# A change to a kernel

A Trainium2 kernel in raw Bass. Each change is traced through the code before it is run; then its result is given, and at the end why.

## The inputs

From the reference program:

~~~python
D_MODEL = 1024
BATCH = 1
SEQ = 512
DEPTH = 2
D_FF = 2816
HEAD_DIM = 64
DA_HEADS = 4
DA_QK = 32
MLA_HEADS = 6
MLA_Q_RANK = 256
MLA_KV_RANK = 128
MLA_NOPE = 64
MLA_ROPE = 32
ROPE_THETA = 10000.0
NSA_HEADS = 6
NSA_KV_HEADS = 2
NSA_GROUP = NSA_HEADS // NSA_KV_HEADS
NSA_CMP_LEN = 32
NSA_CMP_STRIDE = 16
NSA_CMP_HIDDEN = 128
NSA_SLC_LEN = 64
NSA_TOPN = 16
NSA_WINDOW = 512
FORCE_BONUS = 100.0
Q_BLOCK = 128
SLC_Q_BLOCK = 64
NEG_INF = -1e30
RMS_EPS = 1e-6
MIX_WIDTH = (DA_HEADS + MLA_HEADS + NSA_HEADS) * HEAD_DIM
IN_SPLITS = (
    DA_HEADS * 2 * DA_QK,
    DA_HEADS * 2 * DA_QK,
    DA_HEADS * HEAD_DIM,
    MLA_Q_RANK,
    MLA_KV_RANK,
    MLA_ROPE,
    NSA_HEADS * HEAD_DIM,
    NSA_KV_HEADS * HEAD_DIM,
    NSA_KV_HEADS * HEAD_DIM,
    NSA_KV_HEADS * HEAD_DIM,
    NSA_KV_HEADS * HEAD_DIM,
    NSA_KV_HEADS * HEAD_DIM,
    NSA_KV_HEADS * HEAD_DIM,
    3 * NSA_HEADS,
)
D_IN = sum(IN_SPLITS)
_drawn_inputs = setup_inputs
def setup_inputs(seed: int = 0) -> dict:
    key = jax.random.key(seed)
    k = jax.random.split(key, 24)
    def nrm(kk, shape, scale):
        return jax.random.normal(kk, shape, jnp.float32) * scale
    D, F, L = D_MODEL, D_FF, DEPTH
    return {
        "x": nrm(k[0], (BATCH, SEQ, D), 1.0),
        "c": nrm(k[1], (BATCH, D), 1.0),
        "ada_w": nrm(k[2], (L, D, 9 * D), 0.5 * D ** -0.5),
        "ada_b": nrm(k[3], (L, 9 * D), 0.02),
        "norm_ffn1": 1.0 + nrm(k[4], (L, D), 0.01),
        "norm_mix": 1.0 + nrm(k[5], (L, D), 0.01),
        "norm_ffn2": 1.0 + nrm(k[6], (L, D), 0.01),
        "ffn1_w_in": nrm(k[7], (L, D, 2 * F), D ** -0.5),
        "ffn1_w_out": nrm(k[8], (L, F, D), F ** -0.5),
        "ffn2_w_in": nrm(k[9], (L, D, 2 * F), D ** -0.5),
        "ffn2_w_out": nrm(k[10], (L, F, D), F ** -0.5),
        "w_in": nrm(k[11], (L, D, D_IN), D ** -0.5),
        "w_out": nrm(k[12], (L, MIX_WIDTH, D), MIX_WIDTH ** -0.5),
        "da_lambda": nrm(k[13], (L, 4, DA_QK), 0.1),
        "da_subln": 1.0 + nrm(k[14], (L, 2 * DA_QK), 0.01),
        "mla_q_norm": 1.0 + nrm(k[15], (L, MLA_Q_RANK), 0.01),
        "mla_kv_norm": 1.0 + nrm(k[16], (L, MLA_KV_RANK), 0.01),
        "mla_w_uq": nrm(k[17], (L, MLA_Q_RANK, MLA_HEADS * (MLA_NOPE + MLA_ROPE)), MLA_Q_RANK ** -0.5),
        "mla_w_ukv": nrm(k[18], (L, MLA_KV_RANK, MLA_HEADS * (MLA_NOPE + HEAD_DIM)), MLA_KV_RANK ** -0.5),
        "nsa_cmp_pos": nrm(k[19], (L, 2, NSA_CMP_LEN, HEAD_DIM), 0.1),
        "nsa_cmp_w1": nrm(k[20], (L, 2, NSA_CMP_LEN * HEAD_DIM, NSA_CMP_HIDDEN), (NSA_CMP_LEN * HEAD_DIM) ** -0.5),
        "nsa_cmp_w2": nrm(k[21], (L, 2, NSA_CMP_HIDDEN, HEAD_DIM), NSA_CMP_HIDDEN ** -0.5),
        "final_norm": 1.0 + nrm(k[22], (D,), 0.01),
    }
def setup_inputs(seed=0):
    import zlib
    import numpy as np
    out = dict(_drawn_inputs(seed))
    spreads = {}
    factors = {'norm_ffn1': 8.0,
     'norm_mix': 8.0,
     'norm_ffn2': 8.0,
     'da_lambda': 25.524,
     'da_subln': 64.0,
     'mla_q_norm': 8.0,
     'mla_kv_norm': 8.0,
     'nsa_cmp_pos': 6.064,
     'final_norm': 31.521}
    for name, (base, spread) in spreads.items():
        noise = np.random.default_rng([zlib.crc32(name.encode()), seed]).standard_normal(out[name].shape)
        drawn = base * np.exp(spread * noise) if base else spread * noise
        out[name] = __import__('jax').numpy.asarray(drawn.astype(out[name].dtype))
    for name, factor in factors.items():
        out[name] = (out[name] * factor).astype(out[name].dtype)
    return out
~~~

## The kernel

This version passes the check below. Parts that the changes do not touch are left out, as marked.

~~~python
from contextlib import ExitStack
import concourse.bass as bass
from concourse import mybir
F32 = mybir.dt.float32
F32R = mybir.dt.float32r
BF16 = mybir.dt.bfloat16
ACT = mybir.ActivationFunctionType
ALU = mybir.AluOpType
AX = mybir.AxisListType
P = 128
D = 1024
T = 512
L = 2
# ... lines 14 to 16 left out
QT = T // P
# ... lines 18 to 23 left out
DA_H, DA_QK, MLA_H, NSA_H, HD = 4, 32, 6, 6, 64
MLA_QR, MLA_KVR, MLA_ROPE = 256, 128, 32
NC, NCP = 31, 32
CMP_LEN, CMP_STRIDE = 32, 16
# ... lines 28 to 31 left out
FFN_UNITS = FFN_IN + FFN_OUT
MIX_IN, MIX_UP, MIX_OUT = 19, 3, KT
MIX0 = FFN_UNITS
# ... lines 35 to 38 left out
PC = 3
NM = 9 * KT
PIECES = NM // PC
FIRST = 6
# ... lines 43 to 45 left out
CHUNK = PC * P
IN_TILES = ["cq0", "cq1", "ckv", "krg", "aq0", "aq1", "ak0", "ak1", "av0", "av1",
            "nq0", "kc", "vc", "nq1", "nq2", "ks", "kw", "vs", "vw"]
UP0 = 10
UNIT_OF = {n: (i if i < UP0 else i + MIX_UP) for i, n in enumerate(IN_TILES)}
JOBS = [("cq0", 0, "AV"), ("cq1", 1, "AV"), ("ckv", 2, "AV"), ("krg", 3, "AV"), ("aq0", 4, "A"),
# ... lines 52 to 63 left out
BANK = {n: b for n, b, _ in JOBS}
JOB = {n: i for i, (n, _, _) in enumerate(JOBS)}
def reads(name, engine):
    return sum(engine in r for _, _, r in JOBS[:JOB[name] + 1])
COUNTED = [n for n, _, _ in JOBS
           if n not in IN_TILES and n[:2] != "uq" and n not in ("ukv1", "ukv3", "ukv5")]
# ... lines 70 to 72 left out
    return same[-1] if same else None
class Group:
# ... lines 75 to 82 stand in the diff
S_STEPS = NSA.s0 + NSA.n
T_STEPS = NSA.t0 + NSA.n
O_HEADS = MLA_H + DA_H + NSA_H
HEAD0 = {"da": 0, "mla": DA_H, "nsa": DA_H + MLA_H}
VOWN = 135
def build(nc, a, out):
    with ExitStack() as ctx:
# ... lines 90 to 100 left out
        def sb(name, shape, dt=F32):
            t = at(name, place[0], shape, dt)
            place[0] = where[name][1]
            return t
        def sem(name):
            return ctx.enter_context(nc.semaphore(name))
# ... lines 107 to 159 left out
        probT = [sb(f"probT{i}", [P, QT, P]) for i in range(3)]
# ... lines 161 to 165 left out
        ada_start = at("ada_start", where["mix"][1], [P, FIRST, KT, CHUNK])
# ... lines 167 to 178 left out
        av = sb("av", [P, QT, DA_H * HD])
# ... lines 180 to 183 left out
        nk = sb("nk", [HD + 2, 2, 2, T])
        nv = sb("nv", [P, 2, QT, P])
        kc2 = sb("kc2", [P, 2, 2, T + 2 * CMP_STRIDE])
        cw1 = sb("cw1", [P, 2, 16 * P])
        pcT = at("pcT", where["cw1"][0], [96, 2, T])
        assert place[0] <= where["ao"][0]
        nvt = sb("nvt", [P, T])
        cw2 = sb("cw2", [P, 2, HD])
        cposh = sb("cposh", [P, 2])
        chid = sb("chid", [P, 2, 2 * NC])
        kcmp = sb("kcmp", [HD + 2, 2, NC])
        vpad = sb("vpad", [96, 2, 3 * HD])
        sce = sb("sce", [P, NSA_H, NCP])
        scp = sb("scp", [P, 2, NSA_H, NCP])
        sc6 = sb("sc6", [P, 4, NSA_H])
        assert place[0] <= limit, place[0] - limit
        bank = [ctx.enter_context(nc.psum_tensor(f"bank{i}", [P, T], F32)) for i in range(8)]
# ... lines 201 to 208 left out
        ada_landed = sem("ada_landed")
        start_landed = [sem(f"start_landed{i}") for i in range(FIRST)]
# ... lines 211 to 216 stand in the diff
        unit_done = sem("unit_done")
        silu_ready = sem("silu_ready")
# ... lines 219 to 239 left out
        job_done = sem("job_done")
# ... lines 241 to 243 left out
        read_v = sem("read_v")
        own_v = sem("own_v")
# ... lines 246 to 248 left out
        ao_done = sem("ao_done")
# ... lines 250 to 263 left out
        o_copied = sem("o_copied")
# ... lines 265 to 271 left out
        RA, RV = reads(JOBS[-1][0], "A"), reads(JOBS[-1][0], "V")
        block = ctx.enter_context(nc.Block())
        def settled(eng):
            eng.sem_inc(passed, 1)
        @block.sync
        def _(sp):
            sp.dma_start(craw[:, :], a["c"]).then_inc(c_landed, 16)
            for k in range(KT):
                sp.dma_start(x[:, k, :], a["x"][:, k, :]).then_inc(x_landed, 16)
            for dst, src in [(ada_bias[:, :], "ada_b"), (gains[:, :, :, :], "gains"),
                             (fgain[:, :], "fgain"), (small[:, :, :], "small"), (coef[:, :, :], "coef"),
                             (lamw[:, :, :, :], "lam"), (ident[:, :], "ident"), (halves[:, :], "halves"),
# ... lines 284 to 290 stand in the diff
                sp.wait_ge(lo_ready, l * UNITS + u + 1)
                sp.dma_start(raw[u0 % RAW][:, 0:width],
                             src[bass.ds(l * n_src + v, 1), :, :].rearrange("o p c -> p (o c)")
                             ).then_inc(raw_landed[u0 % RAW], 16)
            def stream(l, u0, src, n_src, width, v0=0):
                n = n_src - v0
                with sp.Fori(0, n // RAW) as it:
# ... lines 298 to 312 left out
            for k in range(KT):
                sp.wait_ge(out_ready, k + 1)
                sp.dma_start(out[:, k, :], mix[:, k, :]).then_inc(out_written, 16)
            sp.wait_ge(out_written, 16 * KT)
        @block.gpsimd
        def _(pool):
# ... lines 319 to 328 left out
            def squares(n, piece=None):
                for m in range(1, ADDS + 1):
                    if piece is not None and m < ADDS:
# ... lines 332 to 335 left out
                    if m > 1:
# ... lines 337 to 345 stand in the diff
                with pool.Fori(0, IN_PIECES + 1) as j:
                    ada(l * PIECES + j)
                squares(l * 3 + 1, l * PIECES + IN_PIECES + 1)
                pool.wait_ge(unit_done, l * UNITS + MIX0 + SPLIT)
                settled(pool)
                for r in (0, HD):
                    pool.dma_start(aq[r + DA_QK:r + DA_QK + 2, :, :], a["da_q_rows"]).then_inc(rows_landed, 16)
# ... lines 353 to 368 stand in the diff
                squares(l * 3 + 3, l * PIECES + PIECES - FIRST + 1)
        @block.tensor
        def _(pe):
            def block3(dst, slot, b, r_hi, r_lo, first, last, cols=P):
                hi = w_hi[slot][:, b * P:b * P + cols]
                lo = w_lo[slot][:, b * P:b * P + cols]
                pe.matmul(dst, hi, r_hi, start=first, stop=False)
                pe.matmul(dst, hi, r_lo, start=False, stop=False)
# ... lines 377 to 379 left out
            def column_sums(steps):
                pe.wait_ge(acc_step, steps)
# ... lines 382 to 385 left out
            def norm(n):
# ... lines 387 to 395 left out
                for i in range(QT):
                    pe.wait_ge(diag_ready, n * QT + i + 1)
# ... lines 398 to 456 left out
            def job(l, name):
                before = earlier(name)
                if before:
                    if "A" in JOBS[JOB[before]][2]:
                        pe.wait_ge(read_a, l * RA + reads(before, "A"))
                    if "V" in JOBS[JOB[before]][2]:
                        pe.wait_ge(read_v, l * RV + reads(before, "V"))
# ... lines 464 to 486 left out
            def turn_values(l, name, src, rows, width):
                d = job(l, name)
                settled(pe)
                for i in range(QT):
# ... lines 491 to 498 stand in the diff
                        s = g.per * t + j
                        if g.kind == "mla":
                            q_op, k_op = mq[0:96, h, i * P:n], mk[0:96, h, 0:n]
                        elif g.kind == "da":
                            r = slice(HD * j, HD * j + DA_QK + 2)
# ... lines 504 to 532 stand in the diff
                    for j in range(i + 1):
                        if g.kind == "mla":
                            v_op = mv[:, j, h * HD:(h + 1) * HD]
                        elif g.kind == "da":
# ... lines 537 to 554 stand in the diff
                pe.wait_ge(start_landed[p], 16)
                for k in range(KT):
                    mm = pe.matmul(bank[p // 2][0:1, 0:CHUNK], cond[:, k:k + 1], ada_start[:, p, k, :],
# ... lines 558 to 571 left out
            with pe.Fori(0, L) as l:
# ... lines 573 to 578 left out
                def latent_sums(name, parts):
                    d = job(l, name)
                    for n, j in enumerate(parts):
                        pe.wait_ge(read_a, l * RA + reads(("cq0", "cq1", "ckv")[j], "A"))
# ... lines 583 to 588 left out
                pe.wait_ge(read_a, l * RA + reads("krg", "A"))
# ... lines 590 to 593 left out
                def latent_values(h):
                    pe.wait_ge(read_a, l * RA + reads(f"ukv{h}", "A"))
# ... lines 596 to 612 left out
                for j in range(2):
                    pe.wait_ge(read_a, l * RA + reads(f"av{j}", "A"))
# ... lines 615 to 625 stand in the diff
                    d = job(l, f"ast{j}")
# ... lines 627 to 633 stand in the diff
                d = job(l, "cmph")
                for c in range(2):
                    for n in range(16):
                        mm = pe.matmul(d[:, c * P:c * P + 2 * (NC + 2)].rearrange("p (g n) -> p g n", g=2),
                                       cw1[:, c, n * P:(n + 1) * P],
                                       kc2[:, c, :, 2 * n:2 * n + CMP_STRIDE * (NC + 1) + 1:CMP_STRIDE],
                                       start=(n == 0), stop=(n == 15))
# ... lines 641 to 646 stand in the diff
                    mm = pe.matmul(d[0:NC, P + gg * HD:P + (gg + 1) * HD], chid[:, 1, gg * NC:(gg + 1) * NC],
                                   cw2[:, 1, :], start=True, stop=True)
                mm.then_inc(job_done, 1)
                in_tile(l, "ks")
                pe.wait_ge(read_a, l * RA + reads("cmpo", "A"))
                pe.wait_ge(ao_done, l * 2 + 2)
                for i in range(QT):
# ... lines 654 to 659 left out
                def turn_compressed(i):
                    pe.wait_ge(sc_ready, l * QT + 1 + i)
# ... lines 662 to 671 left out
                pe.wait_ge(read_a, l * RA + reads("vs", "A"))
# ... lines 673 to 676 left out
                pe.wait_ge(read_a, l * RA + reads("vw", "A"))
# ... lines 678 to 684 stand in the diff
                    pe.wait_ge(resid_ready, (l * 3 + 1) * KT + m + 1)
# ... lines 686 to 694 left out
        def job_ready(eng, l, name):
            if name in IN_TILES:
                eng.wait_ge(unit_done, l * UNITS + MIX0 + UNIT_OF[name] + 1 + SPLIT)
            elif name in ("ukv1", "ukv3", "ukv5"):
                eng.wait_ge(unit_done, l * UNITS + MIX0 + UP0 + int(name[3]) // 2 + 1 + SPLIT)
# ... lines 700 to 708 left out
        def _(act):
            def half(l, u, turn=0, per=0):
# ... lines 711 to 714 left out
                act.activation(w_hi[u % SPLIT][:, 0:w], raw[u % RAW][:, 0:w], ACT.Copy).then_inc(hi_ready, 1)
# ... lines 716 to 732 left out
            def square(l, p, m, turn=0, per=0):
                act.wait_ge(resid_ready, (l * 3 + p) * KT + turn * per + m + 1 + 3)
                act.wait_ge(ssq_ready, (l * 3 + p + 1) * ADDS + turn * per + m - 2)
                src = x[:, m, :] if not per else x[:, bass.ds(turn * per + m, 1), :].rearrange("p o t -> p (o t)")
                act.activation(sqb[m % 3][:, :], src, ACT.Square).then_inc(sq_ready, 1)
            def ffn(l, q, base):
                def tile(f, turn=0, per=0):
# ... lines 740 to 744 left out
                    dst = act_hi[:, f, :] if not per else \
                        act_hi[:, bass.ds(turn * per + f, 1), :].rearrange("p o t -> p (o t)")
                    act.activation(dst, wb[f % 2][:, :], ACT.Copy).then_inc(act_hi_ready, 1)
# ... lines 748 to 764 left out
                with act.Fori(0, 2) as turn:
                    for m in range(3):
# ... lines 767 to 774 stand in the diff
                        s = g.s0 + g.per * t + j
                        act.wait_ge(max_ready, l * S_STEPS + s + 1)
# ... lines 777 to 807 stand in the diff
            act.wait_ge(c_landed, 16)
# ... lines 809 to 814 left out
            for p in range(FIRST // 2):
                act.wait_ge(row_done, p + 1)
# ... lines 817 to 823 stand in the diff
                half(l, 0)
# ... lines 825 to 828 left out
                def next_half(name):
                    half(l, MIX0 + UNIT_OF[name] + 2)
                for j, name in enumerate(("cq0", "cq1", "ckv")):
# ... lines 832 to 836 left out
                act.activation(glog[64:82, :], bank[3][64:82, :], ACT.Copy).then_inc(read_a, 1)
                def differential(name):
                    job_ready(act, l, name)
                    dst, sc = (aq, float(DA_QK ** -0.5)) if name[1] == "q" else (ak, 1.0)
# ... lines 841 to 844 left out
                def latent_half(j):
                    act.wait_ge(latf_ready, l * 3 + j + 1)
                    act.activation(lat_hi[:, j, :], mix[:, j, :], ACT.Copy).then_inc(lat_hi_ready, 1)
# ... lines 848 to 866 left out
                for name in ("av0", "av1"):
                    next_half(name)
                    job_ready(act, l, name)
                    act.activation(avt[int(name[2])], bank[BANK[name]][:, :], ACT.Copy).then_inc(read_a, 1)
                for h in range(MLA_H):
                    job_ready(act, l, f"ukv{h}")
                    act.activation(mq[0:HD, h, :], bank[h % 2][0:HD, :], ACT.Copy,
                                   scale=float(96 ** -0.5)).then_inc(read_a, 1)
                    if h >= 2:
                        job_ready(act, l, f"mvT{h - 2}")
                    act.activation(mvt[h % 2][HD:P, :], bank[2 + h % 2][HD:P, :], ACT.Copy)
# ... lines 878 to 885 stand in the diff
                def queries(name):
                    next_half(name)
                    job_ready(act, l, name)
                    h, src = 2 * int(name[2]), bank[BANK[name]]
                    act.activation(nq[0:HD, h, :], src[0:HD, :], ACT.Copy, scale=float(HD ** -0.5))
                    act.activation(nq[0:HD, h + 1, :], src[HD:P, :], ACT.Copy, scale=float(HD ** -0.5)
                                   ).then_inc(read_a, 1)
                queries("nq0")
# ... lines 894 to 926 left out
                def compressed_exp(i):
                    act.wait_ge(read_v, l * RV + reads(f"sc{i}", "V"))
                    act.activation(scp[:, i % 2, :, :], sce[:, :, :], ACT.Exp).then_inc(sc_exp, 1)
                def compressed_turned(i):
                    job_ready(act, l, f"pcT{i}")
                    act.activation(pcT[:, :, i * P:(i + 1) * P],
                                   bank[BANK[f"pcT{i}"]][0:96, 0:2 * P].rearrange("p (g q) -> p g q", g=2),
                                   ACT.Copy).then_inc(read_a, 1)
                def values(name):
                    job_ready(act, l, name)
                    act.activation(nvt[:, :], bank[BANK[name]][:, :], ACT.Copy).then_inc(read_a, 1)
# ... lines 938 to 949 left out
                values("vw")
                compressed_turned(2)
                compressed_turned(3)
                def pairs(t):
                    if t < 5:
                        mix_half(l, t)
                    if t % 16 == 4 and t > 16:
# ... lines 957 to 963 stand in the diff
                    u = MIX0 + MIX_IN + MIX_UP + m + 2
# ... lines 965 to 973 left out
        def _(dve):
            own = [0]
            def low(l, u, turn=0, per=0):
                w = unit_width(u)
                dve.wait_ge(hi_ready, l * UNITS + turn * per + u + 1)
                dve.tensor_tensor(w_lo[u % SPLIT][:, 0:w], raw[u % RAW][:, 0:w],
                                  w_hi[u % SPLIT][:, 0:w].bitcast(F32), ALU.subtract).then_inc(lo_ready, 1)
# ... lines 981 to 988 left out
            def norm(l, n):
                scale = (3 * n + 1) * KT
                dve.wait_ge(mods_ready, l * PIECES + FIRST + (PIECES - FIRST if n else 0))
# ... lines 992 to 1014 left out
            def gate(l, p, factor):
                g = (3 * p + 2) * KT
                dve.wait_ge(mods_ready, l * PIECES + FIRST + {0: 2, 1: PIECES - FIRST, 2: PIECES - FIRST}[p])
# ... lines 1018 to 1021 left out
            def ada_steps(src, steps, acc=None):
                acc = ada_acc[:, :] if acc is None else acc
                for k in range(KT):
                    if k == 0:
                        dve.tensor_scalar(acc, src[:, 0, :], cond[:, 0:1], None, ALU.mult).then_inc(acc_step, 1)
                    else:
                        dve.wait_ge(acc_step, steps + k)
# ... lines 1029 to 1033 left out
            def modulations(piece, column):
                dve.wait_ge(colsum_done, piece + 1)
                if isinstance(piece, int):
                    dst, bias = mods[:, column:column + PC], ada_bias[:, piece * PC:(piece + 1) * PC]
                else:
                    dst, bias = mods[:, bass.ds(column, PC)], ada_bias[:, bass.ds(piece * PC, PC)]
                dve.tensor_tensor(dst, ada_bank[:, 0:PC], bias, ALU.add).then_inc(mods_ready, 1)
            def ffn(l, q, base):
# ... lines 1042 to 1067 left out
                def out_tile(m, turn=0, per=0):
# ... lines 1069 to 1080 left out
                    if per:
                        modulations(piece + FIRST, turn * (per * PC) + m * PC
                                    + ((IN_PIECES + FIRST) * PC if q == 0 else 0))
# ... lines 1084 to 1088 left out
            def mine(ins):
                own[0] += 1
# ... lines 1091 to 1098 stand in the diff
                        s = g.s0 + g.per * t + j
# ... lines 1100 to 1106 stand in the diff
                    c = s % 8
                    dve.wait_ge(exp_done, l * S_STEPS + s + g.per)
                    mine(dve.reciprocal(row_inv[:, c:c + g.per], row_sum[:, c:c + g.per]))
                    wait_mine(l)
                    p = prob[s % 4][:, 0:n]
                    if g.kind == "mla":
                        dve.tensor_scalar(p, p, row_inv[:, c:c + 1], None, ALU.mult).then_inc(p_ready, 1)
                    elif g.kind == "nsa":
                        gi = (b + 1) * NSA_H + h
                        dve.tensor_scalar(p, p, row_inv[:, c:c + 1], gates[:, i, gi:gi + 1], ALU.mult, ALU.mult
                                          ).then_inc(p_ready, 1)
                    else:
                        p2 = prob[(s + 1) % 4][:, 0:n]
                        mine(dve.tensor_scalar(p2, p2, row_inv[:, c + 1:c + 2],
                                               neg_lam[:, bass.ds(l, 1)], ALU.mult, ALU.mult))
# ... lines 1122 to 1135 stand in the diff
                                  ).then_inc(mix_ready, 1)
            def start_steps(n):
                dve.wait_ge(start_landed[2 * n], 16)
                ada_steps(ada_start[:, 2 * n, :, :], n * KT, start_acc[n])
# ... lines 1140 to 1146 left out
            dve.tensor_copy(mask_b[:, :], mix[:, 0, 0:P]).then_inc(setup_v, 1)
            dve.tensor_copy(cmask_b[:, :, :].rearrange("p (a i) n -> p a (i n)", a=2), mix[:, 1:3, 0:2 * NSA_H * NCP]
# ... lines 1149 to 1160 stand in the diff
            dve.wait_ge(x_landed, 16 * KT)
            with dve.Fori(0, L) as l:
                own[0] = 0
                low(l, 0)
                low(l, 1)
# ... lines 1166 to 1168 left out
                def next_low(name):
                    low(l, MIX0 + UNIT_OF[name] + 2)
# ... lines 1171 to 1175 left out
                dve.wait_ge(read_a, l * RA + reads("stq", "A"))
# ... lines 1177 to 1181 left out
                dve.wait_ge(read_a, l * RA + reads("stkv", "A"))
# ... lines 1183 to 1192 left out
                ins.then_inc(read_v, 4)
# ... lines 1194 to 1203 left out
                ins.then_inc(read_v, 1)
                next_low("av0")
                dve.wait_ge(read_a, l * RA + reads("gT", "A"))
# ... lines 1207 to 1210 left out
                def turned_latent(h):
                    job_ready(dve, l, f"mvT{h}")
                    dve.tensor_copy(mv[:, :, h * HD:(h + 1) * HD],
                                    bank[BANK[f"mvT{h}"]][:, 0:QT * HD].rearrange("p (i d) -> p i d", d=HD)
                                    ).then_inc(read_v, 1)
                for h in range(MLA_H):
                    job_ready(dve, l, f"ukv{h}")
                    dve.wait_ge(read_v, l * RV + (reads(f"uq{h - 1}", "V") if h else reads("krg", "V")))
                    dve.tensor_tensor(rt1[64:96, :], bank[h % 2][64:96, :], rope[64:96, :], ALU.mult)
                    mine(dve.tensor_tensor(rt2[64:96, :], bank[h % 2][96:128, :], rope[96:128, :], ALU.mult))
                    wait_mine(l)
# ... lines 1222 to 1243 stand in the diff
                                           dagain[:, bass.ds(l, 1)], ALU.is_le, ALU.mult))
                    wait_mine(l)
# ... lines 1246 to 1264 stand in the diff
                    for g in range(2):
                        ins = dve.tensor_copy(nk[0:HD, int(name == "kw"), g, :],
                                              bank[BANK[name]][g * HD:(g + 1) * HD, :])
                    ins.then_inc(read_v, 1)
                def compressed(i):
                    job_ready(dve, l, f"sc{i}")
                    scores = bank[BANK[f"sc{i}"]][:, 0:NSA_H * NCP].rearrange("p (h n) -> p h n", n=NCP)
# ... lines 1272 to 1274 left out
                    if i:
                        dve.wait_ge(sc_exp, l * QT + i)
                    dve.tensor_tensor(sce[:, :, :], scores,
                                      sc6[:, 0, :].unsqueeze(2).to_broadcast([P, NSA_H, NCP]), ALU.subtract
                                      ).then_inc(read_v, 1)
                    dve.wait_ge(sc_exp, l * QT + i + 1)
# ... lines 1281 to 1298 left out
                next_low("vw")
                for b, name in enumerate(("vsT", "vwT")):
                    job_ready(dve, l, name)
                    dve.tensor_copy(nv[:, b, :, :], bank[BANK[name]][:, :].rearrange("p (i d) -> p i d", d=P)
                                    ).then_inc(read_v, 1)
                def pairs(t):
                    if 1 <= t < 6:
# ... lines 1306 to 1312 stand in the diff
                    u = MIX0 + MIX_IN + MIX_UP + m
                    if m < KT - 1:
                        low(l, u + 2)
                    residual(l, 1, m, unit_done, l * UNITS + u + 1 + SPLIT)
                    if m == KT - 1:
                        low(l, u + 2)
# ... lines 1319 to 1340 left out
def kernel(**inputs):
# ... lines 1342 to 1384 left out
    uq = v["mla_w_uq"].reshape(L, 2, P, MLA_H, 96)
    uq = np.concatenate([uq, uq[..., 80:], uq[..., 64:80]], axis=4)
# ... lines 1387 to 1394 left out
    pos = np.zeros((L, P, 2, 2, CMP_STRIDE, 2), np.float32)
    pos[..., 0] = v["nsa_cmp_pos"].reshape(L, 2, 16, P).transpose(0, 3, 1, 2)[:, :, :, None, :]
# ... lines 1397 to 1435 left out
~~~

## The check

Each version is built for the chip and then run in the instruction-level simulator with its race detector on. The run must end, and the outputs must be finite and agree with the reference within bounds. A version can fail by a data race, a semaphore race, a deadlock, NaN or inf, wrong values, a read of memory that it has not written, or a refusal by the build. The simulator fills memory that was never written with NaN and refuses most reads of bytes that still belong to an earlier tile.

## Change 1, to the kernel above

~~~diff
--- before.py
+++ after.py
@@ -75,8 +75,21 @@
     def __init__(self, kind, heads, per_value, branches, s0, t0, o0, ahead):
         self.kind, self.heads, self.per, self.branches = kind, heads, per_value, branches
         self.s0, self.t0, self.o0, self.ahead = s0, t0, o0, ahead
-        self.steps = [(h, i, b) for h in range(heads) for i in range(QT) for b in range(branches)]
+        self.steps = [(h, i, b) for h in range(heads) for i in reversed(range(QT)) for b in range(branches)]
         self.n = len(self.steps)
+def chain(groups):
+    return [(g, t) for g in groups for t in range(g.n)]
+def ahead_of(steps, p, less=0):
+    start = steps[0][0]
+    due = []
+    for q in range(start.ahead, len(steps)):
+        g, t = steps[q]
+        lead = g.ahead - less
+        if less and g is not start and t == 1:
+            lead += 1
+        if q - lead == p:
+            due.append(steps[q])
+    return due
 MLA = Group("mla", MLA_H, 1, 1, 0, 0, 0, 3)
 DA = Group("da", DA_H, 2, 1, MLA.n, MLA.n, MLA_H, 2)
 NSA = Group("nsa", NSA_H, 1, 2, MLA.n + 2 * DA.n, MLA.n + DA.n, MLA_H + DA_H, 3)
@@ -211,6 +224,7 @@
         row_done = sem("row_done")
         row_copied = sem("row_copied")
         rows_landed = sem("rows_landed")
+        cmp_landed = sem("cmp_landed")
         nrows_landed = sem("nrows_landed")
         hi_ready = sem("hi_ready")
         lo_ready = sem("lo_ready")
@@ -284,7 +298,9 @@
                              (rope[:, :], "rope"), (valid[:, :], "valid"), (mix[:, 0, 0:P], "mask"),
                              (mix[:, 1:3, 0:2 * NSA_H * NCP], "cmask")]:
                 sp.dma_start(dst, a[src]).then_inc(const_landed, 16)
-            sp.wait_ge(start_landed[3], 16)
+            for p in range(2, FIRST):
+                sp.wait_ge(start_landed[p - 2], 16)
+                sp.dma_start(ada_start[:, p, :, :], a["ada_w"][p, :, :, :]).then_inc(start_landed[p], 16)
             def load(l, u0, src, n_src, width, u_in, j=None):
                 u = u0 if j is None else u0 + j
                 v = u_in if j is None else u_in + j
@@ -337,9 +353,7 @@
                         pool.wait_ge(ssq_ready, n * ADDS + m - 1)
                     pool.tensor_tensor(ssq[:, :], sqb[0][:, :] if m == 1 else ssq[:, :], sqb[m % 3][:, :],
                                        ALU.add).then_inc(ssq_ready, 1)
-            for p in range(FIRST):
-                if p >= 2:
-                    pool.wait_ge(start_landed[p - 2], 16)
+            for p in range(2):
                 pool.dma_start(ada_start[:, p, :, :], a["ada_w"][p, :, :, :]).then_inc(start_landed[p], 16)
             squares(0)
             with pool.Fori(0, L) as l:
@@ -353,16 +367,18 @@
                     pool.dma_start(ak[r + DA_QK:r + DA_QK + 2, :, :], a["da_k_rows"]).then_inc(rows_landed, 16)
                 pool.wait_ge(pv_done, l * T_STEPS + MLA.n + DA.n)
                 settled(pool)
-                for dst, src in [(cw1[:, :, :], "cmp_w1"), (cw2[:, :, :], "cmp_w2"), (kc2[:, :, :, T:T + 2 * CMP_STRIDE].rearrange("p a g t -> p (a g) t"), "cmp_pos")]:
-                    if src == "cmp_w2":
-                        pool.wait_ge(ao_done, l * 2 + 2)
-                        settled(pool)
+                pos = kc2[:, :, :, T:T + 2 * CMP_STRIDE].rearrange("p a g t -> p (a g) t")
+                for dst, src in [(cw1[:, :, :], "cmp_w1"), (pos, "cmp_pos")]:
                     pool.dma_start(dst, a[src][bass.ds(l, 1), :, :, :].rearrange("o p a b -> p (o a) b")
-                                   ).then_inc(nrows_landed, 16)
+                                   ).then_inc(cmp_landed, 16)
                 for dst, src in [(nq[HD:HD + 2, :, :], a["nsa_q_rows"]),
-                                 (nk[HD:HD + 2, :, :, :].rearrange("p a b t -> p (a b) t"), a["nsa_k_rows"]),
-                                 (kcmp[HD:HD + 2, :, :], a["cmp_k_rows"])]:
+                                 (nk[HD:HD + 2, :, :, :].rearrange("p a b t -> p (a b) t"), a["nsa_k_rows"])]:
                     pool.dma_start(dst, src).then_inc(nrows_landed, 16)
+                pool.wait_ge(ao_done, l * 2 + 2)
+                settled(pool)
+                pool.dma_start(cw2[:, :, :], a["cmp_w2"][bass.ds(l, 1), :, :, :].rearrange("o p a b -> p (o a) b")
+                               ).then_inc(nrows_landed, 16)
+                pool.dma_start(kcmp[HD:HD + 2, :, :], a["cmp_k_rows"]).then_inc(nrows_landed, 16)
                 pool.memset(vpad[:, :, :], 0.0).then_inc(pool_ready, 1)
                 squares(l * 3 + 2)
                 ada(l * PIECES + PIECES - FIRST)
@@ -491,8 +507,9 @@
                     mm = pe.transpose(d[:, i * width:(i + 1) * width], src[rows, i * P:(i + 1) * P],
                                       ident[rows, rows])
                 mm.then_inc(job_done, 1)
-            def attention(l, g):
-                def scores(t):
+            def attention(l, groups, before_turns=None):
+                start, steps = groups[0], chain(groups)
+                def scores(g, t):
                     h, i, b = g.steps[t]
                     n = (i + 1) * P
                     for j in range(g.per):
@@ -504,29 +521,30 @@
                             q_op, k_op = aq[r, h, i * P:n], ak[r, h, 0:n]
                         else:
                             q_op, k_op = nq[:, h, i * P:n], nk[:, b, h // 3, 0:n]
-                        if s >= 4:
+                        if g.s0 + s - start.s0 >= 4:
                             pe.wait_ge(exp_done, l * S_STEPS + g.s0 + s - 3)
                         d = bank[(g.s0 + s) % 4]
                         pe.matmul(d[:, 0:n], q_op, k_op, start=True, stop=False)
                         pe.matmul(d[:, i * P:n], ident_b[:, :], mask_b[:, :], start=False,
                                   stop=True).then_inc(s_ready, 1)
-                def turn(t):
+                def turn(g, t):
                     h, i, b = g.steps[t]
                     pe.wait_ge(p_ready, l * T_STEPS + g.t0 + t + 1)
-                    if t >= 2:
+                    p = g.t0 + t - start.t0
+                    if p >= 2:
                         pe.wait_ge(pt_ready, l * T_STEPS + g.t0 + t - 1)
                     src = prob[(g.s0 + g.per * t) % 4]
                     for j in range(i + 1):
-                        mm = pe.transpose(bank[4 + t % 2][:, j * P:(j + 1) * P], src[:, j * P:(j + 1) * P],
+                        mm = pe.transpose(bank[4 + p % 2][:, j * P:(j + 1) * P], src[:, j * P:(j + 1) * P],
                                           ident[:, :])
                     mm.then_inc(t_done, 1)
-                def values(t):
+                def values(g, t):
                     h, i, b = g.steps[t]
                     pe.wait_ge(pt_ready, l * T_STEPS + g.t0 + t + 1)
                     o = g.o0 + h
-                    if i == 0 and b == 0 and h >= 2:
+                    if i == QT - 1 and b == 0 and o - start.o0 >= 2:
                         pe.wait_ge(o_copied, l * O_HEADS + o - 1)
-                    d = bank[6 + h % 2][0:HD, i * P:(i + 1) * P]
+                    d = bank[6 + (o - start.o0) % 2][0:HD, i * P:(i + 1) * P]
                     if g.kind == "nsa" and b == 0:
                         pe.matmul(d, vpad[:, h // 3, (h % 3) * HD:(h % 3 + 1) * HD],
                                   pcT[:, h // 3, i * P:(i + 1) * P], start=True, stop=False)
@@ -537,18 +555,20 @@
                             v_op = av[:, j, h * HD:(h + 1) * HD]
                         else:
                             v_op = nv[:, b, j, (h // 3) * HD:(h // 3 + 1) * HD]
-                        mm = pe.matmul(d, v_op, probT[t % 3][:, j, :], start=(j == 0 and g.kind != "nsa"),
+                        mm = pe.matmul(d, v_op, probT[(g.t0 + t - start.t0) % 3][:, j, :], start=(j == 0 and g.kind != "nsa"),
                                        stop=(j == i and b == g.branches - 1))
                     mm.then_inc(pv_done, 1)
-                for t in range(g.ahead):
-                    scores(t)
-                for t in range(g.n):
-                    turn(t)
-                    if t + g.ahead < g.n:
-                        scores(t + g.ahead)
-                    if t:
-                        values(t - 1)
-                values(g.n - 1)
+                for t in range(start.ahead):
+                    scores(start, t)
+                if before_turns:
+                    before_turns()
+                for p, step in enumerate(steps):
+                    turn(*step)
+                    for due in ahead_of(steps, p):
+                        scores(*due)
+                    if p:
+                        values(*steps[p - 1])
+                values(*steps[-1])
             pe.wait_ge(pool_ready, 2)
             pe.wait_ge(setup_a, 1)
             for p in range(1, FIRST, 2):
@@ -615,11 +635,9 @@
                     turn_values(l, f"avT{j}", avt[j], slice(0, 128), P)
                 latent_values(MLA_H - 1)
                 pe.wait_ge(read_a, l * RA + reads(f"mvT{MLA_H - 1}", "A"))
-                pe.wait_ge(read_v, l * RV + reads(f"mvT{MLA_H - 1}", "V"))
-                attention(l, MLA)
+                pe.wait_ge(read_v, l * RV + reads(f"uq{MLA_H - 1}", "V"))
                 pe.wait_ge(rows_landed, l * 64 + 64)
-                pe.wait_ge(o_copied, l * O_HEADS + MLA_H)
-                attention(l, DA)
+                attention(l, (MLA, DA), lambda: pe.wait_ge(read_v, l * RV + reads(f"mvT{MLA_H - 1}", "V")))
                 in_tile(l, "nq0")
                 for j in range(2):
                     pe.wait_ge(osq_ready, l * 2 + 1 + j)
@@ -627,7 +645,7 @@
                     pe.matmul(d[:, :], halves[:, :], prob[j][:, :], start=True, stop=True).then_inc(job_done, 1)
                 for name in ("kc", "vc", "nq1"):
                     in_tile(l, name)
-                pe.wait_ge(nrows_landed, l * 96 + 96)
+                pe.wait_ge(cmp_landed, l * 32 + 32)
                 pe.wait_ge(o_copied, l * O_HEADS + MLA_H + DA_H)
                 pe.wait_ge(read_v, l * RV + reads("kc", "V"))
                 pe.wait_ge(read_a, l * RA + reads("vc", "A"))
@@ -641,6 +659,7 @@
                 mm.then_inc(job_done, 1)
                 in_tile(l, "nq2")
                 pe.wait_ge(read_a, l * RA + reads("cmph", "A"))
+                pe.wait_ge(nrows_landed, l * 64 + 64)
                 d = job(l, "cmpo")
                 pe.matmul(d[0:HD, 0:2 * NC], cw2[:, 0, :], chid[:, 0, :], start=True, stop=True)
                 for gg in range(2):
@@ -678,7 +697,7 @@
                 turn_values(l, "vwT", nvt, slice(0, 128), P)
                 pe.wait_ge(read_a, l * RA + RA)
                 pe.wait_ge(read_v, l * RV + RV)
-                attention(l, NSA)
+                attention(l, (NSA,))
                 for m in range(KT):
                     u = MIX0 + MIX_IN + MIX_UP + m
                     unit_wait(l, u)
@@ -767,8 +786,9 @@
                         out_tile(m, turn, 3)
                 out_tile(6)
                 out_tile(7)
-            def attention(l, g, between=None):
-                def exps(t):
+            def attention(l, groups, between=None):
+                start, steps = groups[0], chain(groups)
+                def exps(g, t):
                     h, i, b = g.steps[t]
                     n = (i + 1) * P
                     for j in range(g.per):
@@ -777,31 +797,35 @@
                         act.activation(prob[s % 4][:, 0:n], bank[s % 4][:, 0:n], ACT.Exp,
                                        bias=neg_max[:, s % 8:s % 8 + 1], accum_out=row_sum[:, s % 8:s % 8 + 1]
                                        ).then_inc(exp_done, 1)
-                def copy_turned(t):
+                def copy_turned(g, t):
                     h, i, b = g.steps[t]
                     act.wait_ge(t_done, l * T_STEPS + g.t0 + t + 1)
-                    if t >= 3:
+                    p = g.t0 + t - start.t0
+                    if p >= 3:
                         act.wait_ge(pv_done, l * T_STEPS + g.t0 + t - 2)
-                    act.activation(probT[t % 3][:, 0:i + 1, :], bank[4 + t % 2][:, 0:(i + 1) * P].rearrange(
+                    act.activation(probT[p % 3][:, 0:i + 1, :], bank[4 + p % 2][:, 0:(i + 1) * P].rearrange(
                         "p (j q) -> p j q", q=P), ACT.Copy).then_inc(pt_ready, 1)
-                def copy_out(h):
+                def copy_out(g, h):
                     act.wait_ge(pv_done, l * T_STEPS + g.t0 + (h + 1) * QT * g.branches)
                     n = HEAD0[g.kind] + h
                     dst = ao[(h % 2) * HD:(h % 2 + 1) * HD, h // 2, :] if g.kind == "da" else \
                         mix[(n % 2) * HD:(n % 2 + 1) * HD, n // 2, :]
-                    act.activation(dst, bank[6 + h % 2][0:HD, :], ACT.Copy).then_inc(o_copied, 1)
-                per_head = QT * g.branches
-                for t in range(g.ahead):
-                    exps(t)
-                for t in range(g.n):
-                    copy_turned(t)
-                    if t + g.ahead < g.n:
-                        exps(t + g.ahead)
-                    if t % per_head == 2 and t > per_head:
-                        copy_out(t // per_head - 1)
+                    act.activation(dst, bank[6 + (g.o0 + h - start.o0) % 2][0:HD, :], ACT.Copy).then_inc(o_copied, 1)
+                for t in range(start.ahead):
+                    exps(start, t)
+                former = None
+                for p, (g, t) in enumerate(steps):
+                    copy_turned(g, t)
+                    for due in ahead_of(steps, p):
+                        exps(*due)
+                    per_head = QT * g.branches
+                    if t % per_head == 2:
+                        if former:
+                            copy_out(*former)
+                        former = (g, t // per_head)
                     if between:
-                        between(t)
-                copy_out(g.heads - 1)
+                        between(p)
+                copy_out(*former)
             def mix_half(l, k):
                 act.activation(h_hi[:, k, :], mix[:, k, :], ACT.Copy).then_inc(mix_hi_ready, 1)
             act.wait_ge(pool_ready, 3)
@@ -817,7 +841,7 @@
                 if p:
                     act.wait_ge(colsum_done, 2 * p)
                 act.activation(start_row, bank[p][0:1, 0:CHUNK], ACT.Copy).then_inc(row_copied, 1)
-                if p == 1:
+                if p == 0:
                     act.wait_ge(setup_v, 4)
                     act.activation(lexp[:, :, :], lsum[:, :, :], ACT.Exp).then_inc(setup_a, 1)
             with act.Fori(0, L) as l:
@@ -878,8 +902,7 @@
                     act.activation(mk[0:HD, h, :], bank[2 + h % 2][0:HD, :], ACT.Copy).then_inc(read_a, 1)
                     if h % 2 == 1:
                         half(l, MIX0 + UP0 + h // 2 + 2)
-                attention(l, MLA)
-                attention(l, DA)
+                attention(l, (MLA, DA))
                 for j in range(2):
                     act.wait_ge(clamped, l * 2 + j + 1)
                     act.activation(prob[j][:, :], prob[j][:, :], ACT.Square, scale=1.0 / SUB).then_inc(osq_ready, 1)
@@ -957,7 +980,7 @@
                         k = 5 + t // 16 - 1
                         act.wait_ge(o_copied, l * O_HEADS + NSA.o0 + 2 * (t // 16))
                         mix_half(l, k)
-                attention(l, NSA, pairs)
+                attention(l, (NSA,), pairs)
                 act.wait_ge(o_copied, l * O_HEADS + O_HEADS)
                 mix_half(l, 7)
                 for m in range(KT):
@@ -1091,8 +1114,9 @@
                 ins.then_inc(own_v, 1)
             def wait_mine(l):
                 dve.wait_ge(own_v, l * VOWN + own[0])
-            def attention(l, g, between=None):
-                def maxima(t):
+            def attention(l, groups, between=None):
+                start, steps = groups[0], chain(groups)
+                def maxima(g, t):
                     h, i, b = g.steps[t]
                     n = (i + 1) * P
                     for j in range(g.per):
@@ -1100,7 +1124,7 @@
                         dve.wait_ge(s_ready, l * S_STEPS + s + 1)
                         dve.tensor_reduce(neg_max[:, s % 8:s % 8 + 1], bank[s % 4][:, 0:n], AX.X, ALU.max,
                                           negate=True).then_inc(max_ready, 1)
-                def weights(t):
+                def weights(g, t):
                     h, i, b = g.steps[t]
                     n = (i + 1) * P
                     s = g.s0 + g.per * t
@@ -1122,14 +1146,14 @@
                         wait_mine(l)
                         dve.scalar_tensor_tensor(p, p, row_inv[:, c:c + 1], p2, ALU.mult, ALU.add
                                                  ).then_inc(p_ready, 1)
-                for t in range(g.ahead):
-                    maxima(t)
-                for t in range(g.n):
-                    weights(t)
-                    if t and t + g.ahead - 1 < g.n:
-                        maxima(t + g.ahead - 1)
+                for t in range(start.ahead):
+                    maxima(start, t)
+                for p, (g, t) in enumerate(steps):
+                    weights(g, t)
+                    for due in ahead_of(steps, p, 1):
+                        maxima(*due)
                     if between:
-                        between(t)
+                        between(p)
             def mix_low(l, k):
                 dve.wait_ge(mix_hi_ready, l * KT + k + 1)
                 dve.tensor_tensor(h_lo[:, k, :], mix[:, k, :], h_hi[:, k, :].bitcast(F32), ALU.subtract
@@ -1149,12 +1173,12 @@
                             ).then_inc(setup_v, 1)
             dve.wait_ge(setup_v, 1)
             dve.tensor_reduce(lsum[:, :, :], lprod[:, :, :, :], AX.X, ALU.add).then_inc(setup_v, 1)
+            start_steps(2)
             dve.wait_ge(setup_a, 2)
             dve.tensor_tensor(ldif[:, :], lexp[:, :, 1], lexp[:, :, 0], ALU.subtract).then_inc(setup_v, 1)
             dve.wait_ge(setup_v, 5)
             dve.tensor_tensor(neg_lam[:, :], ldif[:, :], coef[:, :, 0], ALU.subtract)
             dve.tensor_tensor(dagain[:, :], small[:, :, 3], coef[:, :, 1], ALU.mult).then_inc(setup_v, 1)
-            start_steps(2)
             dve.wait_ge(colsum_done, FIRST)
             dve.tensor_tensor(mods[:, 0:FIRST * PC], ada_bank[:, 0:FIRST * PC], ada_bias[:, 0:FIRST * PC], ALU.add
                               ).then_inc(mods_ready, FIRST)
@@ -1222,22 +1246,19 @@
                     dve.tensor_tensor(mq[64:96, h, :], rt1[64:96, :], rt2[64:96, :], ALU.add).then_inc(read_v, 1)
                     if h:
                         turned_latent(h - 1)
-                    if h % 2 == 1:
+                    if h % 2 == 1 and h < MLA_H - 1:
                         low(l, MIX0 + UP0 + h // 2 + 2)
                 for j in range(2):
                     job_ready(dve, l, f"avT{j}")
                     dve.tensor_copy(av[:, :, j * P:(j + 1) * P],
                                     bank[BANK[f"avT{j}"]][:, :].rearrange("p (i d) -> p i d", d=P)).then_inc(read_v, 1)
                 turned_latent(MLA_H - 1)
-                attention(l, MLA)
-                attention(l, DA)
+                attention(l, (MLA, DA), lambda t: low(l, MIX0 + UP0 + MIX_UP + 1) if t == 8 else None)
                 dve.wait_ge(o_copied, l * O_HEADS + DA.o0 + DA_H)
                 for j in range(2):
                     dve.tensor_scalar(prob[j][:, :], ao[:, j, :], CLAMP, -CLAMP, ALU.min, ALU.max
                                       ).then_inc(clamped, 1)
-                for j in range(2):
-                    if j == 0:
-                        next_low("nq0")
+                def sub_norm(j):
                     dve.wait_ge(read_a, l * RA + reads(f"ast{j}", "A"))
                     dve.reciprocal(prob[j][:, :], prob[2 + j][:, :])
                     mine(dve.tensor_scalar(wa[j][:, :], bank[j][:, :], FLT_MAX / SUB ** 2,
@@ -1246,19 +1267,21 @@
                     mine(dve.tensor_tensor(wb[j][:, :], wa[j][:, :], prob[j][:, :], ALU.mult))
                     wait_mine(l)
                     dve.tensor_tensor(mix[:, j, :], ao[:, j, :], wb[j][:, :], ALU.mult).then_inc(ao_done, 1)
-                    if j == 0:
-                        next_low("kc")
+                next_low("nq0")
+                next_low("kc")
                 job_ready(dve, l, "kc")
                 for g in range(2):
                     dve.tensor_copy(kc2[0:HD, 0, g, 0:T], bank[4][g * HD:(g + 1) * HD, :])
                     ins = dve.tensor_copy(kc2[HD:P, 0, g, 0:T - 1], bank[4][g * HD:(g + 1) * HD, 1:T])
                 ins.then_inc(read_v, 1)
                 next_low("vc")
+                sub_norm(0)
                 next_low("nq1")
                 job_ready(dve, l, "nq1")
                 dve.tensor_scalar(nq[0:HD, 2, :], bank[3][0:HD, :], float(HD ** -0.5), None, ALU.mult)
                 dve.tensor_scalar(nq[0:HD, 3, :], bank[3][HD:P, :], float(HD ** -0.5), None, ALU.mult
                                   ).then_inc(read_v, 1)
+                sub_norm(1)
                 next_low("nq2")
                 def window_keys(name):
                     job_ready(dve, l, name)
@@ -1306,7 +1329,7 @@
                         mix_low(l, t - 1)
                     if t % 16 == 6 and t > 16:
                         mix_low(l, 5 + t // 16 - 1)
-                attention(l, NSA, pairs)
+                attention(l, (NSA,), pairs)
                 mix_low(l, 7)
                 gate(l, 1, 1.0)
                 for m in range(KT):
~~~

### Trace

1. Hunks in order.
- `Group.steps` runs `i` from 3 to 0; `chain` and `ahead_of` are new.
- New semaphore `cmp_landed`.
- SP loads `ada_start` pieces 2..5; Pool keeps pieces 0 and 1.
- Pool: `cw1` and `pos` count on `cmp_landed`; nq and nk rows go before the `ao_done` wait; `cw2` and `kcmp` after it.
- PE attention: MLA and DA become one chain. Touches banks 0-7, `probT`, and the waits on `rows_landed`, `o_copied`, `read_v`.
- PE: `cmph` waits `cmp_landed`; `nrows_landed` 64 is awaited before `cmpo`.
- ACT: chained attention; `setup_a` moves to p=0.
- DVE: chained attention; `start_steps(2)` earlier; `low` of unit 14 moved into the chain; `sub_norm(0)` and `sub_norm(1)` after the kc and nq1 copies.

2. Lookahead at the join: MLA.n=24, leads 3 (MLA) and 2 (DA). On PE and ACT, q=23 is due at p=20, nothing at p=21, q=24 at p=22, q=25 at p=23. On DVE the leads are 2 and 1, with t==1 raised to 2: q=23 at p=21, then q=24 and q=25 both at p=23, q=26 at p=25. Order is kept and no step is lost. Could it deadlock? PE p=22 turns step 22 after DVE `weights(22)`, then issues scores s=24,25. DVE `weights(23)` needs only exp 23, which ACT issued at p=20; then maxima 24. PE p=23 turns step 23, whose weights are already done, and issues s=26,27 for maxima 25. ACT's `exps(24)` at p=22 is fed by DVE p=23, which waits on no later ACT step. No cycle.

3. Slots at the join. Scores s=27 reuse bank 3 after `exp_done` 24, so exp 23 is done. `exps(24)` writes prob 0 and 1, last read by turns 20 and 21; ACT has already waited `t_done` 23. `exps(25)` writes prob 2 and 3 after `t_done` 24. `exps(26)` writes prob 0 and 1 after `t_done` 25. `probT[p%3]` and `bank[4+p%2]` are guarded by `pv_done` and `pt_ready` in global step numbers, p=24 included. All close.

4. Output banks 6 and 7. The first step of a head is now `i == QT - 1`; DA head 0 has o=6 and waits `o_copied` 5, so head 4 is out of bank 6. ACT copies MLA head 5 at p=26 after `pv_done` 24, which PE gives at p=24. NSA starts again at o0=10: t=2 sets `former`, t=10 copies head 0, and the last copy follows the loop. Does the reversed `i` lose sums? Each output column range finishes its matmuls before the next starts, and the Trainium skill (PSUM) says a first matmul clears bits, not data. The sums survive.

5. First scores of MLA now precede the `read_v` wait for mvT5. They write banks 0-2, whose MLA users (ukv, uq) are covered by `read_a` mvT5 and `read_v` uq5. Turns and values come after `before_turns`. The JOBS banks of mvT and avT are left out, so this closes only as far as printed. `rows_landed` now precedes MLA; Pool issues those rows on an early `unit_done`, so no cycle.

6. Startup. SP waits `start_landed[0..3]` in turn and raises 2..5; Pool raises 0 and 1 unconditionally. `start_steps(2)` needs piece 4, issued after piece 2. ACT's p=0 exp needs `setup_v` 4, which DVE reaches before `start_steps(2)`. Closed.

7. The moved `low`: UP0+MIX_UP+1=14 equals the old UP0+2+2=14. Its `half` is unchanged, before attention. The later order 14, 15, 16, 17, 18, 19 is intact. PE's vc (unit 15) needs low 15, issued before the kc copies; nq1 (16) needs low 16, issued there too. No cycle appears.

8. Counts: `cmp_landed` gets 2×16=32 per layer against `l * 32 + 32`; `nrows_landed` gets nq, nk, cw2, kcmp = 64 against `l * 64 + 64`. Both agree.

9. Memory under `ao`. `assert place[0] <= where["ao"][0]` follows `cw1`, so nq, nk, kc2 and cw1 lie at or below the start of `ao`; their earlier writes are clear of it. After the assert come nvt (2048 bytes), cw2 (512), cposh (8), chid (496), kcmp (248). Pool holds cw2 back with `pool.wait_ge(ao_done, l * 2 + 2)`, which indicates that cw2 overlays `ao`. `ao[:, j, :]` spans 2×512 fp32, 4096 bytes. With offsets from nvt's start, cw2 is at 2048..2560, cposh 2560..2568 and, with sizes rounded up to 32 bytes, chid 2592..3088. If `ao` begins at d≥0 and meets cw2, then d<2560 and its end exceeds 4096, so chid is wholly inside `ao`.

10. Who orders chid's write after the last read of `ao`? Before the change, PE waited `nrows_landed` 96 ahead of `cmph`; those 96 included cw2, issued only after `ao_done` 2. So chid, computed from `cmph`, came after both sub-norms. DVE also finished both sub-norms before the kc `read_v`.

11. After the change PE issues `cmph` on `cmp_landed`, `o_copied`, `read_v` of kc and `read_a` of vc. Pool raises `cmp_landed` with no `ao_done` wait. DVE gives the kc `read_v` before `sub_norm(0)`, and `sub_norm(1)` comes after the nq1 copies: `dve.tensor_tensor(mix[:, j, :], ao[:, j, :], wb[j][:, :], ALU.mult)`. The result of `cmph` is read (`read_a` of cmph), and chid must be filled before PE's `cmpo`. PE's `nrows_landed` wait stands after `read_a` of cmph, too late to guard that write.

12. Could another path restore the order? PE's nq1 precedes cmph, but DVE signals nq1 before `sub_norm(1)`. `low(19)`, the first after `sub_norm(1)`, serves unit 19, two tiles beyond nq2. PE's own `ao_done` wait comes after `cmpo`. ACT's handling of cmph is left out; an explicit `ao_done` wait there would close it, and none is printed. On the printed lines the chid write and the `ao` read are unordered.

13. Other moves: prob 0..3 and wa/wb in the sub-norm keep their `mine` chain, and `RV` stands before NSA. Bank 0 and 1 reads in the sub-norm are guarded by PE's `ao_done` wait before the compressed scores; whether nq2 uses one of those banks is left out.

14. Weighing: the chain, counts and startup hold. The likeliest fault is the lost order between `sub_norm` reading `ao` and the compressed-path write of chid (and cposh) over it, a data race in the first layer. It depends on the left-out layout and on ACT having no own wait. The forecast is a data race, with moderate confidence.

Verdict before the run: it fails with a data race (chance of passing: 42 in 100).

### Result

The version failed with a data race.

~~~text
RaceCondition: Single-core race (core 0)
WRITE(cposh_128) without proper synchronization with prior op READ(ao_119) which is DVE instruction #580, but this WRITE is only synchronized with DVE instructions through #575.
Prior Instruction I-10065 : DVE TensorTensor wait:S[own_v]>=R[DVE_tmp_10062] out=[dt.float32@mix_102_set:[[4096, 128], [1, 512]]] in=[dt.float32@ao_119_set:[[1024, 128], [1, 512]], dt.float32@wb0_63_set:[[512, 128], [1, 512]]] op=AluOpType.mult  update:S[ao_done]++1
Current Instruction I-7280 : ACT Activation wait:S[job_done]>=R[Activation_tmp_7277] out=[dt.float32@cposh_128_set:[[2, 128], [1, 1]]] in=[dt.float32@bank6_set+32:[[512, 128], [1, 1]], 0, 1, 0] func=ActivationFunctionType.Copy 
~~~

## Trying a fix

Steps 9 to 12 found this: the READ is `ao_119` by DVE #580 in `sub_norm(1)`, the WRITE `cposh_128` on ACT, synchronized with DVE only through #575. A wait on `ao_done` before `cmph` supplies the order for `cposh` and `chid` alike.

~~~diff
--- before.py
+++ after.py
@@ -647,4 +647,5 @@
                     in_tile(l, name)
                 pe.wait_ge(cmp_landed, l * 32 + 32)
+                pe.wait_ge(ao_done, l * 2 + 2)
                 pe.wait_ge(o_copied, l * O_HEADS + MLA_H + DA_H)
                 pe.wait_ge(read_v, l * RV + reads("kc", "V"))
~~~

ACT reads bank 6 only after `cmph` signals `job_done`, and PE now starts `cmph` after both `ao_done` increments of the layer, so #580 precedes the write. DVE needs `nq1`, which PE issues earlier, and `read_a` of `ast1`, which precedes that of `vc`. The risk is a deadlock if ACT's left-out half for unit 18 follows its `cmph` read, or another race hidden by this one. The bound through #575 makes the deadlock unlikely. Chance of passing: 82 in 100.

The patched version passed the check.

The run confirms that an `ao_done` wait ahead of `cmph` cures the race; the patched version was not run on a chip. The cause's "in `sub_norm(1)`" is false: `wb0` and the unshifted `ao` are `sub_norm(0)`. The forecast also leaned on #575 against a deadlock, but #575 comes before #580 and before `low` of unit 18, so it does not show where ACT's half for unit 18 stands. The place of that half and the order of `ast1` before `vc` rest on left-out lines; the run only shows that no deadlock came. The patch gives up the overlap of `cmph` with the sub-norms; `cw1` still loads early.

## Why change 1 failed

Bytes that two tensors share may be written only after the last read of the old one, so an order must lead from that read to the write. The Trainium skill's architecture page calls unsynced concurrent access to the same memory a real hazard.

Before the change PE waited `nrows_landed` 96 ahead of `cmph`. That count included `cw2`, which Pool issued only after `ao_done` reached `l * 2 + 2`. DVE also ran both sub-norms before the `kc` copies.

On a chip an early write could corrupt `ao` before its read; the actual timing was not run.

The trace in hindsight. The forecast of a data race was right. Steps 9 to 11 decided it, and they hold.

Steps 11 and 12 put `chid` and `sub_norm(1)` forward, and step 14 puts `chid` first without saying which sub-norm. Step 14 does name `cposh`, and step 11 places the `kc` signal before `sub_norm(0)`; the reported pair is `cposh` against `sub_norm(0)`.

Step 9 inferred the overlay from the `cw2` guard, because the address of `ao` is left out; the message confirms it for `cposh`. Step 12's doubt about an unseen ACT wait is settled: ACT was ordered with DVE only up to what is likely the last `kc` copy. Steps 5 and 13 left bank assignments open. The patched version keeps that code, apart from the added wait, and met no fault in the simulator.

To carry over. When a wait is split, moved later or removed, list the writes into overlaid buffers that it ordered indirectly. Check that each such write still follows the last read of the old bytes, especially when that read also moves later.
